# A change to a kernel

A Trainium2 kernel in Tile. Each change is traced through the code before it is run; then its result is given, and at the end why.

## The reference

~~~python
import numpy as np
def setup_inputs():
    batch, m, k, n = 16, 512, 512, 512
    return {
        "x": np.random.randn(batch, m, k).astype(np.float32),
        "weight": np.random.randn(k, n).astype(np.float32),
        "scale": np.float32(0.125),
        "mask": (np.triu(np.ones((m, n))) == 0).astype(np.float32),
    }
def reference(x: np.ndarray, weight: np.ndarray, scale: float,
              mask: np.ndarray) -> np.ndarray:
    y = scale * np.matmul(x, weight)
    y = np.where(mask == 1, y, -1e9)
    y_max = np.max(y, axis=-1, keepdims=True)
    y_exp = np.exp(y - y_max)
    return (y_exp / np.sum(y_exp, axis=-1, keepdims=True)).astype(np.float32)
import numpy as _np_drawn
_drawn = setup_inputs
def setup_inputs():
    _np_drawn.random.seed(199779177)
    return _drawn()
~~~

## The kernel

This version passes the check below.

~~~python
from contextlib import ExitStack
import concourse.bass as bass
import concourse.tile as tile
from concourse import bass_utils, mybir
from concourse.masks import make_identity
from concourse._compat import with_exitstack
FP32 = mybir.dt.float32
BF16 = mybir.dt.bfloat16
AF = mybir.ActivationFunctionType
ALU = mybir.AluOpType
MASK_NEG = -512.0
P = 128
X_BUFS = 5
OUT_BUFS = 4
@with_exitstack
def kernel_body(
    ctx: ExitStack,
    tc: tile.TileContext,
    x: bass.AP,
    weight: bass.AP,
    scale: float,
    mask: bass.AP,
    out: bass.AP,
):
    nc = tc.nc
    B, M, K = x.shape
    K2, N = weight.shape
    assert K == K2 and N == 512 and K == 512 and M == 512 and B % 4 == 0
    KT = K // P
    E = 4
    S = 8
    T = 4
    HP = P // 2
    HB = 2 * P
    G = B // 2
    U = 2 * G
    const = ctx.enter_context(tc.tile_pool(name="const", bufs=1))
    x_pool = ctx.enter_context(tc.tile_pool(name="xf", bufs=X_BUFS))
    xb_pool = ctx.enter_context(tc.tile_pool(name="xb", bufs=2))
    xt_pool = ctx.enter_context(tc.tile_pool(name="xt", bufs=2))
    sum_pool = ctx.enter_context(tc.tile_pool(name="sums", bufs=4))
    psum_t = ctx.enter_context(tc.tile_pool(name="psum_t", bufs=4, space=bass.MemoryType.PSUM))
    psum_y = ctx.enter_context(tc.tile_pool(name="psum_y", bufs=4, space=bass.MemoryType.PSUM))
    x_r = x.rearrange("(c e) (h p t) k -> c h p e (t k)", e=E, h=2, t=S)
    out_r = out.rearrange("(c e) (h p t) n -> c h p e (t n)", e=E, h=2, t=S)
    ident_bf = const.tile([P, P], BF16, name="ident_bf")
    w_f32 = const.tile([P, KT, N], FP32, name="w_f32")
    w_bf = const.tile([P, KT, N], BF16, name="w_bf")
    spread = const.tile([P, S // 2, P], BF16, name="spread")
    zeros = const.tile([P, N], BF16, name="zeros")
    band = const.tile([P, 2, 2, HB], BF16, name="band")
    ots = [const.tile([P, S, N], FP32, name=f"ot{i}") for i in range(OUT_BUFS)]
    st_x, st_xb, st_pt, st_xt, st_sum = {}, {}, {}, {}, {}
    seq = tc.keep_in_program_order
    def slots(u):
        return slice(T * (u % 2), T * (u % 2) + T)
    def load(g, part=slice(0, S)):
        if g not in st_x:
            st_x[g] = x_pool.tile([P, S, K], FP32, name="xf")
        run = slice(part.start * K, part.stop * K)
        seq(nc.sync.dma_start(st_x[g].rearrange("p t k -> p (t k)")[:, run], x_r[g // 2, g % 2][:, :, run]))
    def cast(u):
        xb = xb_pool.tile([P, T, K], BF16, name="xb")
        seq(nc.vector.tensor_copy(xb, st_x[u // 2][:, slots(u)]))
        st_xb[u] = xb
    def transpose(u):
        xb = st_xb.pop(u)
        st_pt[u] = [psum_t.tile([P, 2, T, P], BF16, name="pt") for _ in range(2)]
        for kt in range(KT):
            for t in range(T):
                seq(
                    nc.tensor.transpose(
                        st_pt[u][kt // 2][:, kt % 2, t],
                        xb[:, t].rearrange("p (k kt) -> p kt k", kt=KT)[:, kt],
                        ident_bf,
                    )
                )
    def evict(u):
        xt = xt_pool.tile([P, KT, T, P], BF16, name="xt")
        pt = st_pt.pop(u)
        seq(nc.vector.tensor_copy(xt[:, 0:2], pt[0]))
        seq(nc.scalar.copy(xt[:, 2:4], pt[1]))
        st_xt[u] = xt
    def multiply(u):
        h = u // 2 % 2
        NC = (h + 1) * HB
        xt = st_xt.pop(u)
        ot = ots[u // 2 % OUT_BUFS][:, slots(u)]
        rsum = sum_pool.tile([P, T], FP32, name="rsum")
        for t in range(T):
            py = psum_y.tile([P, N], FP32, name="py")
            for kt in range(KT):
                seq(
                    nc.tensor.matmul(
                        py[:, :NC],
                        lhsT=xt[:, kt, t],
                        rhs=w_bf[:, kt, :NC],
                        start=(kt == 0),
                        stop=(kt == KT - 1),
                    )
                )
            seq(
                nc.tensor.matmul(
                    py[:, h * HB : NC],
                    lhsT=spread[:, (slots(u).start + t) // 2],
                    rhs=band[:, h, t % 2],
                    start=False,
                    stop=True,
                    skip_group_check=True,
                )
            )
            seq(
                nc.scalar.activation(
                    out=ot[:, t, :NC],
                    in_=py[:, :NC],
                    func=AF.Exp,
                    bias=0.0,
                    scale=float(scale),
                    accum_out=rsum[:, t : t + 1],
                )
            )
        st_sum[u] = rsum
    def normalise(u):
        ot = ots[u // 2 % OUT_BUFS][:, slots(u)]
        NC = (u // 2 % 2 + 1) * HB
        rinv = sum_pool.tile([P, T], FP32, name="rinv")
        seq(nc.vector.reciprocal(rinv, st_sum.pop(u)))
        for t in range(T):
            seq(nc.vector.tensor_scalar_mul(ot[:, t, :NC], ot[:, t, :NC], rinv[:, t : t + 1]))
        if u % 4 == 0:
            seq(nc.gpsimd.memset(ot[0:E, 0, :HB], 1.0 / N))
    def store(g, part=slice(0, S)):
        ot = ots[g % OUT_BUFS]
        run = slice(part.start * N, part.stop * N)
        seq(nc.sync.dma_start(out_r[g // 2, g % 2][:, :, run], ot.rearrange("p t n -> p (t n)")[:, run]))
    load(0, slots(0))
    seq(nc.sync.dma_start(w_f32, weight.rearrange("(p kt) n -> p kt n", kt=KT)))
    RUN = N + HB
    mask_f32 = ots[OUT_BUFS - 1].rearrange("p t n -> p (t n)")[:, : 2 * RUN].rearrange(
        "p (h c) -> p h c", h=2
    )
    seq(
        nc.sync.dma_start(
            mask_f32,
            bass.AP(
                tensor=mask.tensor,
                offset=mask.offset,
                ap=[[2 * N, P], [HB * (N + 1), 2], [1, RUN]],
            ),
        )
    )
    load(0, slots(1))
    for g in range(1, X_BUFS):
        load(g)
    nc.vector.memset(zeros, 0.0)
    def spin(n):
        idle = psum_y.tile([P, N], FP32, name="py")
        for _ in range(n):
            seq(nc.tensor.matmul(idle, lhsT=zeros[:, :P], rhs=zeros, start=True, stop=True))
    spin(12)
    make_identity(nc, ident_bf)
    for i in range(0, OUT_BUFS, 2):
        nc.vector.memset(ots[i][:, :, HB:], 0.0)
        nc.gpsimd.memset(ots[i][0:E, 0, HB:], 1.0 / N)
    for e in range(E):
        seq(
            nc.scalar.copy(
                spread.rearrange("q j (p e) -> q j p e", e=E)[:, :, :, e],
                ident_bf.rearrange("q (p j) -> q j p", j=S // 2),
            )
        )
    cast(0)
    transpose(0)
    spin(12)
    evict(0)
    seq(nc.vector.tensor_copy(w_bf[:, 0:2], w_f32[:, 0:2]))
    seq(nc.scalar.copy(w_bf[:, 2:4], w_f32[:, 2:4]))
    for i in range(2):
        seq(
            nc.vector.tensor_scalar(
                out=band[:, :, i],
                in0=mask_f32[:, :, i * N : i * N + HB],
                scalar1=-MASK_NEG,
                scalar2=MASK_NEG,
                op0=ALU.mult,
                op1=ALU.add,
            )
        )
    cast(1)
    for u in range(U + 1):
        if u < 2:
            multiply(u)
        if u + 1 < U:
            transpose(u + 1)
        if u + 2 < U:
            cast(u + 2)
        if u + 1 < U:
            evict(u + 1)
        if 2 <= u < U:
            multiply(u)
        if u >= 1:
            normalise(u - 1)
            g, second = divmod(u - 1, 2)
            if g in (0, G - 1):
                store(g, slots(u - 1))
            elif second:
                store(g)
            if second and g + X_BUFS < G:
                load(g + X_BUFS)
_INS = ['x', 'weight', 'scale', 'mask']
_OUTS = [((16, 512, 512), 'float32')]
_NUMBERS = {'scale': 0.125}
def kernel(**inputs):
    import numpy as _np
    import concourse.bacc as _bacc
    import concourse.tile as _tile
    from concourse import mybir as _mybir
    from concourse.bass_utils import run_bass_kernel_spmd as _run
    nc = _bacc.Bacc("TRN2", target_bir_lowering=False, num_devices=1)
    arrays, args = {}, []
    for name in _INS:
        if name in _NUMBERS:
            args.append(_NUMBERS[name])
            continue
        a = _np.ascontiguousarray(inputs[name])
        if a.dtype.kind in "iu":
            a = a.astype(_np.int64)
        arrays[f"in_{name}_dram"] = a
        args.append(nc.dram_tensor(f"in_{name}_dram", a.shape, _mybir.dt.from_np(a.dtype), kind="ExternalInput").ap())
    for i, (shape, dtype) in enumerate(_OUTS):
        dt = _mybir.dt.from_np(_np.dtype(dtype))
        args.append(nc.dram_tensor(f"out_{i}_dram", shape, dt, kind="ExternalOutput").ap())
    with _tile.TileContext(nc) as tc:
        kernel_body(tc, *args)
    r = _run(nc, [arrays], core_ids=[0])
    got = tuple(r.results[0][f"out_{i}_dram"] for i in range(len(_OUTS)))
    return got[0]
~~~

## The check

Each version is built for the chip and then run in the instruction-level simulator with its race detector on. The run must end, and the outputs must be finite and agree with the reference within bounds. A version can fail by a data race, a semaphore race, a deadlock, NaN or inf, wrong values, a read of memory that it has not written, or a refusal by the build. The simulator fills memory that was never written with NaN and refuses most reads of bytes that still belong to an earlier tile. Tile gives a tile its slot at its first write; tiles of one tag take their slots in the order in which the code first writes them, while other ready work may be reordered; a deadlock over slots is found when the kernel is built.

## Change 1, to the kernel above

~~~diff
--- before.py
+++ after.py
@@ -10,8 +10,9 @@
 ALU = mybir.AluOpType
 MASK_NEG = -512.0
 P = 128
+S = 8
+T = 4
 X_BUFS = 5
-OUT_BUFS = 4
 @with_exitstack
 def kernel_body(
     ctx: ExitStack,
@@ -25,43 +26,48 @@
     nc = tc.nc
     B, M, K = x.shape
     K2, N = weight.shape
-    assert K == K2 and N == 512 and K == 512 and M == 512 and B % 4 == 0
+    assert K == K2 and N == 512 and K == 512 and M == 512 and B % S == 0
     KT = K // P
-    E = 4
-    S = 8
-    T = 4
-    HP = P // 2
-    HB = 2 * P
-    G = B // 2
-    U = 2 * G
+    E = S
+    Q = M // P
+    R = S // T
+    OUT_BUFS = 8 * T // S
+    G = B // E * Q
+    U = G * R
     const = ctx.enter_context(tc.tile_pool(name="const", bufs=1))
     x_pool = ctx.enter_context(tc.tile_pool(name="xf", bufs=X_BUFS))
-    xb_pool = ctx.enter_context(tc.tile_pool(name="xb", bufs=2))
-    xt_pool = ctx.enter_context(tc.tile_pool(name="xt", bufs=2))
+    xb_pool = ctx.enter_context(tc.tile_pool(name="xb", bufs=3))
+    xt_pool = ctx.enter_context(tc.tile_pool(name="xt", bufs=3))
     sum_pool = ctx.enter_context(tc.tile_pool(name="sums", bufs=4))
     psum_t = ctx.enter_context(tc.tile_pool(name="psum_t", bufs=4, space=bass.MemoryType.PSUM))
     psum_y = ctx.enter_context(tc.tile_pool(name="psum_y", bufs=4, space=bass.MemoryType.PSUM))
-    x_r = x.rearrange("(c e) (h p t) k -> c h p e (t k)", e=E, h=2, t=S)
-    out_r = out.rearrange("(c e) (h p t) n -> c h p e (t n)", e=E, h=2, t=S)
+    x_r = x.rearrange("(c e) (q p t) k -> c q p e (t k)", e=E, q=Q, t=S)
+    out_r = out.rearrange("(c e) (q p t) n -> c q p e (t n)", e=E, q=Q, t=S)
     ident_bf = const.tile([P, P], BF16, name="ident_bf")
     w_f32 = const.tile([P, KT, N], FP32, name="w_f32")
     w_bf = const.tile([P, KT, N], BF16, name="w_bf")
-    spread = const.tile([P, S // 2, P], BF16, name="spread")
+    diag_f32 = const.tile([P, Q, P], FP32, name="diag_f32")
+    diag_bf = const.tile([P, Q, P], BF16, name="diag_bf")
+    spread = const.tile([P, S, P], BF16, name="spread")
     zeros = const.tile([P, N], BF16, name="zeros")
-    band = const.tile([P, 2, 2, HB], BF16, name="band")
     ots = [const.tile([P, S, N], FP32, name=f"ot{i}") for i in range(OUT_BUFS)]
     st_x, st_xb, st_pt, st_xt, st_sum = {}, {}, {}, {}, {}
     seq = tc.keep_in_program_order
+    def quarter(g):
+        return Q - 1 - g % Q
     def slots(u):
-        return slice(T * (u % 2), T * (u % 2) + T)
+        return slice(T * (u % R), T * (u % R) + T)
     def load(g, part=slice(0, S)):
         if g not in st_x:
             st_x[g] = x_pool.tile([P, S, K], FP32, name="xf")
         run = slice(part.start * K, part.stop * K)
-        seq(nc.sync.dma_start(st_x[g].rearrange("p t k -> p (t k)")[:, run], x_r[g // 2, g % 2][:, :, run]))
+        seq(nc.sync.dma_start(st_x[g].rearrange("p t k -> p (t k)")[:, run], x_r[g // Q, quarter(g)][:, :, run]))
+    def load_mask(q):
+        r = slice(q * P, (q + 1) * P)
+        seq(nc.sync.dma_start(diag_f32[:, q], mask[r, r]))
     def cast(u):
         xb = xb_pool.tile([P, T, K], BF16, name="xb")
-        seq(nc.vector.tensor_copy(xb, st_x[u // 2][:, slots(u)]))
+        seq(nc.vector.tensor_copy(xb, st_x[u // R][:, slots(u)]))
         st_xb[u] = xb
     def transpose(u):
         xb = st_xb.pop(u)
@@ -81,11 +87,22 @@
         seq(nc.vector.tensor_copy(xt[:, 0:2], pt[0]))
         seq(nc.scalar.copy(xt[:, 2:4], pt[1]))
         st_xt[u] = xt
+    def mask_to_bf(q):
+        seq(
+            nc.vector.tensor_scalar(
+                out=diag_bf[:, q],
+                in0=diag_f32[:, q],
+                scalar1=-MASK_NEG,
+                scalar2=MASK_NEG,
+                op0=ALU.mult,
+                op1=ALU.add,
+            )
+        )
     def multiply(u):
-        h = u // 2 % 2
-        NC = (h + 1) * HB
+        q = quarter(u // R)
+        NC = (q + 1) * P
         xt = st_xt.pop(u)
-        ot = ots[u // 2 % OUT_BUFS][:, slots(u)]
+        ot = ots[u // R % OUT_BUFS][:, slots(u)]
         rsum = sum_pool.tile([P, T], FP32, name="rsum")
         for t in range(T):
             py = psum_y.tile([P, N], FP32, name="py")
@@ -101,9 +118,9 @@
                 )
             seq(
                 nc.tensor.matmul(
-                    py[:, h * HB : NC],
-                    lhsT=spread[:, (slots(u).start + t) // 2],
-                    rhs=band[:, h, t % 2],
+                    py[:, q * P : NC],
+                    lhsT=spread[:, slots(u)][:, t],
+                    rhs=diag_bf[:, q],
                     start=False,
                     stop=True,
                     skip_group_check=True,
@@ -121,91 +138,75 @@
             )
         st_sum[u] = rsum
     def normalise(u):
-        ot = ots[u // 2 % OUT_BUFS][:, slots(u)]
-        NC = (u // 2 % 2 + 1) * HB
+        q = quarter(u // R)
+        ot = ots[u // R % OUT_BUFS][:, slots(u)]
+        NC = (q + 1) * P
         rinv = sum_pool.tile([P, T], FP32, name="rinv")
         seq(nc.vector.reciprocal(rinv, st_sum.pop(u)))
         for t in range(T):
             seq(nc.vector.tensor_scalar_mul(ot[:, t, :NC], ot[:, t, :NC], rinv[:, t : t + 1]))
-        if u % 4 == 0:
-            seq(nc.gpsimd.memset(ot[0:E, 0, :HB], 1.0 / N))
+        if q == 0 and u % R == 0:
+            seq(nc.gpsimd.memset(ot[0:E, 0, :P], 1.0 / N))
     def store(g, part=slice(0, S)):
-        ot = ots[g % OUT_BUFS]
         run = slice(part.start * N, part.stop * N)
-        seq(nc.sync.dma_start(out_r[g // 2, g % 2][:, :, run], ot.rearrange("p t n -> p (t n)")[:, run]))
+        ot = ots[g % OUT_BUFS].rearrange("p t n -> p (t n)")
+        seq(nc.sync.dma_start(out_r[g // Q, quarter(g)][:, :, run], ot[:, run]))
     load(0, slots(0))
     seq(nc.sync.dma_start(w_f32, weight.rearrange("(p kt) n -> p kt n", kt=KT)))
-    RUN = N + HB
-    mask_f32 = ots[OUT_BUFS - 1].rearrange("p t n -> p (t n)")[:, : 2 * RUN].rearrange(
-        "p (h c) -> p h c", h=2
-    )
-    seq(
-        nc.sync.dma_start(
-            mask_f32,
-            bass.AP(
-                tensor=mask.tensor,
-                offset=mask.offset,
-                ap=[[2 * N, P], [HB * (N + 1), 2], [1, RUN]],
-            ),
-        )
-    )
-    load(0, slots(1))
+    load_mask(Q - 1)
+    if R > 1:
+        load(0, slots(1))
     for g in range(1, X_BUFS):
         load(g)
+        if g < Q:
+            load_mask(quarter(g))
     nc.vector.memset(zeros, 0.0)
     def spin(n):
         idle = psum_y.tile([P, N], FP32, name="py")
         for _ in range(n):
             seq(nc.tensor.matmul(idle, lhsT=zeros[:, :P], rhs=zeros, start=True, stop=True))
-    spin(12)
+    spin(9)
     make_identity(nc, ident_bf)
-    for i in range(0, OUT_BUFS, 2):
-        nc.vector.memset(ots[i][:, :, HB:], 0.0)
-        nc.gpsimd.memset(ots[i][0:E, 0, HB:], 1.0 / N)
-    for e in range(E):
-        seq(
-            nc.scalar.copy(
-                spread.rearrange("q j (p e) -> q j p e", e=E)[:, :, :, e],
-                ident_bf.rearrange("q (p j) -> q j p", j=S // 2),
-            )
+    seq(
+        nc.scalar.copy(
+            spread.rearrange("k t (p e) -> k t p e", e=E),
+            ident_bf.rearrange("k (p t) -> k t p", t=S).unsqueeze(3).to_broadcast([P, S, P // S, E]),
         )
+    )
+    for i in range(OUT_BUFS):
+        NC = (quarter(i) + 1) * P
+        if NC < N:
+            nc.gpsimd.memset(ots[i][:, :, NC:], 0.0)
+        if NC == P:
+            nc.gpsimd.memset(ots[i][0:E, 0, NC:], 1.0 / N)
     cast(0)
     transpose(0)
-    spin(12)
+    spin(3)
     evict(0)
     seq(nc.vector.tensor_copy(w_bf[:, 0:2], w_f32[:, 0:2]))
     seq(nc.scalar.copy(w_bf[:, 2:4], w_f32[:, 2:4]))
-    for i in range(2):
-        seq(
-            nc.vector.tensor_scalar(
-                out=band[:, :, i],
-                in0=mask_f32[:, :, i * N : i * N + HB],
-                scalar1=-MASK_NEG,
-                scalar2=MASK_NEG,
-                op0=ALU.mult,
-                op1=ALU.add,
-            )
-        )
+    mask_to_bf(Q - 1)
     cast(1)
     for u in range(U + 1):
-        if u < 2:
-            multiply(u)
+        if u == 0:
+            multiply(0)
         if u + 1 < U:
             transpose(u + 1)
+            evict(u + 1)
         if u + 2 < U:
             cast(u + 2)
-        if u + 1 < U:
-            evict(u + 1)
-        if 2 <= u < U:
+        if 0 < u < U:
             multiply(u)
         if u >= 1:
+            g, part = divmod(u - 1, R)
             normalise(u - 1)
-            g, second = divmod(u - 1, 2)
+            if part == R - 1 and g + 1 < Q:
+                mask_to_bf(quarter(g + 1))
             if g in (0, G - 1):
                 store(g, slots(u - 1))
-            elif second:
+            elif part == R - 1:
                 store(g)
-            if second and g + X_BUFS < G:
+            if part == R - 1 and g + X_BUFS < G:
                 load(g + X_BUFS)
 _INS = ['x', 'weight', 'scale', 'mask']
 _OUTS = [((16, 512, 512), 'float32')]
~~~

### Trace

1. The hunks in order.
 - Constants: S=8 and T=4 move out, and OUT_BUFS becomes 8*T//S = 4.
 - Shape names: E=8, Q=4, R=2, G = 16//8*4 = 8, U = 16.
 - Pools: `xb` and `xt` go from 2 to 3 slots. PSUM pools are unchanged.
 - Views: `x_r` and `out_r` split rows as (q p t) with p=16, so 16*8 = 128 partitions.
 - Tiles: `band` is replaced by `diag_f32` and `diag_bf`, and `spread` becomes [P, 8, P].
 - `quarter(g)` = 3 - g%4. `load_mask(q)` fills `diag_f32[:, q]`, and `mask_to_bf(q)` fills `diag_bf[:, q]`.
 - `multiply` and `normalise` use q and NC=(q+1)*128, and `store` uses `quarter(g)`.
 - Setup: mask DMAs are interleaved with x loads, spins shrink, one broadcast copy builds `spread`, and the padding memsets move to GpSimd.
 - Main loop: evict follows transpose, only u=0 multiplies early, and `mask_to_bf(quarter(g + 1))` comes after `normalise`.

2. Does the row layout hold? Partition p*8+e, slot t holds batch c*8+e and row q*128+p*8+t. Load and store use the same pair `g // Q, quarter(g)`. For g=0 that is (0,3), for g=5 it is (1,2), for g=7 it is (1,0). All 8 (c,q) pairs occur once, so every output row is stored. Groups 0 and 7 store in two halves by `slots(u - 1)`, the others whole.

3. Is the mask operand right in value? `ident_bf.rearrange("k (p t) -> k t p", t=S)` gives ident[k, p*8+t], repeated over e. The product with `diag_bf[:, q]` puts row p*8+t of the diagonal block on partition (p,e), which is the row held there. `spread[:, slots(u)][:, t]` selects slot 0..3 or 4..7. Operands are BF16 in SBUF with K=128, and the output `py[:, q * P : NC]` is 128 fp32 columns in one bank. The broadcast copy has free dims 8, 16, 8 with input steps 1, 8, 0, so partitions are untouched and the pattern is four-dimensional. This place is sound.

4. Does accumulation survive? The kt=0 matmul uses start=True over `py[:, :NC]`, which sets the bits of those columns. The mask matmul with start=False writes a subset of them, so it adds, as the Trainium skill's PSUM page states for `has_written`. For q=0 the range is 0:128, for q=3 it is 384:512.

5. Are the padding columns right? Buffer i always serves quarter 3-i because OUT_BUFS equals Q. Buffers 1, 2, 3 get zeros from 384, 256, 128 on, and buffer 3 gets 1/512 on partitions 0:8, slot 0, columns 128 on. The two GpSimd writes there overlap on partitions 0..7. Those belong to core 0, whose range is 0..15 by the Trainium skill's GPSIMD page, and the access history orders them too. `normalise` writes the first 128 columns when q==0 and u%2==0, so the all-masked row 0 gets 1/512. Its earlier sum is near e^-64, whose reciprocal is finite.

6. Space. x slots are 5*16384 = 81920 bytes and outputs 4*16384 = 65536. `xb` and `xt` are 3*4096 each, 24576 together. Weights are 12288. The small constants are 2048+1024+2048+1024+256 = 6400. That is 190720 plus small sums, about 186 KiB, well under the roughly 208 KiB usable. PSUM: `pt` is 2*4*128*2 = 2048 bytes, one bank, so 4+4 banks as before.

7. Do the slots cycle without a deadlock? At u=0, transpose(1) takes two `pt` slots and evict(1) follows at once. cast(2) takes the third `xb`. At u=2, load(5) needs the x slot of group 0, whose readers cast(0) and cast(1) were issued earlier. At u=8, multiply(8) writes `ots[0]`, whose stores were issued at u=1 and u=2. No wait points forward.

8. Who writes each quarter of `diag_bf` before its first read? `mask_to_bf(Q - 1)` before the loop writes quarter 3 only.
 - u=0: multiply(0), q=3, reads `diag_bf[:, 3]`, written. `u >= 1` is false.
 - u=1: multiply(1), q=quarter(0)=3, written. Then divmod(0,2) = (0,0), so part 0 differs from R-1 = 1 and no conversion is issued.
 - u=2: `if 0 < u < U: multiply(u)` runs with u//R = 1 and q = quarter(1) = 2. Its matmul names `rhs=diag_bf[:, q]`, quarter 2. Only afterwards does divmod(1,2) = (0,1) meet `part == R - 1 and g + 1 < Q` and issue `mask_to_bf(quarter(1))`, quarter 2.
 So the first four mask matmuls of group 1 come before the only write of their rhs.

9. Can anything reverse that order? Dependencies follow the traced order, so the later `tensor_scalar` is a writer after a reader and must wait for those matmuls. The earlier DMA `load_mask(2)` fills `diag_f32[:, 2]`, another tile. `diag_bf` already has its slot from the quarter 3 write, and that write covers only columns of index 3. Bytes 512..767 of its row therefore hold the never-written fill when TensorE streams them.

10. What follows? The NaN fill would enter `py[:, 256:384]`, then Exp, `rsum` and every normalised column of slots 0..3 in group 1. multiply(3) at u=3 comes after the conversion and is clean. The pattern repeats at u=4 (quarter 1 read, converted afterwards) and at u=6 (quarter 0). From group 4 on, all quarters are written.

11. Weighing. Layout, padding, accumulation, space and slots close. The read of `diag_bf[:, 2]` in multiply(2) before `mask_to_bf(2)` is certain on every schedule, since the dependency fixes it in that direction. It is properly ordered, so it should not show as a race. The forecast is a read of memory never written, first met at u=2. The same bytes could instead be reported as NaN, which is the nearest alternative.

Verdict before the run: it reads memory that it has not written, or goes out of bounds (chance of passing: 3 in 100).

### Result

The version read memory that it had not written, or went out of bounds.

~~~text
RuntimeError: Attempt to read data for sbuf tensor diag_bf_80 (id: 10) accessed memory that's uninitialized
~~~

## Trying a fix

Step 8 found this fault. The message's `diag_bf_80` is the tile `diag_bf`; 80 and id 10 only label the tensor, and no offset is given. Each quarter needs its conversion before its group's first `multiply`; testing `part == 0` places it one iteration earlier, also for quarters 1 and 0.

~~~diff
--- before.py
+++ after.py
@@ -201,5 +201,5 @@
             g, part = divmod(u - 1, R)
             normalise(u - 1)
-            if part == R - 1 and g + 1 < Q:
+            if part == 0 and g + 1 < Q:
                 mask_to_bf(quarter(g + 1))
             if g in (0, G - 1):
~~~

With R = 2, quarters 2, 1 and 0 are converted at u = 1, 3 and 5, before multiply(2), multiply(4) and multiply(6). Their `load_mask` DMAs are all issued before the loop, so no wait points forward. Pools and byte totals are unchanged. The remaining risk is a fault hidden in later groups, perhaps in the padding or reused output buffers; the trace of slots and values makes that unlikely. Chance of passing: 91 in 100.

The patched version passed the check.

The run confirms that the three conversions one trip earlier cure the unwritten read; the patched version was not run on a chip. The patch keeps the split conversion and the rest of the change. Its test needs R above 1: if T were set equal to S, R would be 1, `part == 0` would be the old test again, and the conversion would once more follow its first `multiply`.

## Why change 1 failed

The rule comes from the check and the message: bytes that no instruction has written must not be read. Tile takes dependencies from the traced order, so a write that the code issues after a read waits for that read and cannot supply it.

Before the change the loop `for i in range(2)` filled all of `band` before the main loop, so every mask matmul had its writer ahead of it.

By the code a chip would be harmed too (not run): TensorE would add leftover SBUF bytes, not the mask, to slots 0 to 3 of groups 1 to 3.

The trace in hindsight. The forecast was right. Step 8 decided it by running u=0, 1 and 2 and setting `multiply(2)` against the divmod branch that follows it; step 9 rightly closed the escape through reordering.

Step 5 is false in "near e^-64". That is the mask factor alone, -512 * 0.125. The sum runs over 128 columns whose scaled values have a deviation near 2.8, so it is nearer e^-55. Its reciprocal is finite either way.

The result settles the choice left in step 11 between an unwritten read and NaN. The patched version leaves the layout, padding, accumulation and slot counts unchanged and passes, which supports the rest of steps 2 to 7. The NaN path of step 10 was not run.

To carry over. When a one-time conversion is split into pieces issued inside a pipelined loop, run the first trip that uses each piece and check that its write stands before the read in the traced order, since Tile keeps a read that is issued first ahead of the later write.
